# A change to a kernel

A Trainium2 kernel in raw Bass. Each change is traced through the code before it is run; then its result is given, and at the end why.

## The inputs

From the reference program:

~~~python
D_MODEL = 1024
BATCH = 1
SEQ = 512
DEPTH = 1
D_MIX = D_MODEL
D_HGRN = D_MIX // 2
HGRN_HEAD_DIM = 128
HGRN_HEADS = D_HGRN // HGRN_HEAD_DIM
HGRN_CHUNK = 64
D_ATTN = D_MIX - D_HGRN
ATTN_HEAD_DIM = 64
ATTN_HEADS = D_ATTN // ATTN_HEAD_DIM
DILATED_PATTERNS = ((128, 1), (512, 4), (2048, 16))
D_IN_PROJ = 4 * D_HGRN + 3 * D_ATTN
N_EXPERTS = 32
TOP_K = 4
D_EXPERT = D_MODEL
SWIGLU_ALPHA = 1.702
SWIGLU_LIMIT = 7.0
MOE_BLOCK = 128
NORM_EPS = 1e-6
kernel_name = 'hymba_hgrn2_dilated_moe_block'
_drawn_inputs = setup_inputs
def setup_inputs(seed: int = 0) -> dict:
    key = jax.random.key(seed)
    ks = jax.random.split(key, 16)
    f32 = jnp.float32
    nrm = lambda k, shape, scale: jax.random.normal(k, shape, f32) * scale
    return {
        'x': jax.random.normal(ks[0], (BATCH, SEQ, D_MODEL), f32),
        'norm1_g': 1.0 + nrm(ks[1], (DEPTH, D_MODEL), 0.02),
        'w_in': nrm(ks[2], (DEPTH, D_MODEL, D_IN_PROJ), D_MODEL ** -0.5),
        'hgrn_lb_logits': nrm(ks[3], (DEPTH + 1, D_HGRN), 0.5),
        'hgrn_norm_g': 1.0 + nrm(ks[4], (DEPTH, D_HGRN), 0.02),
        'attn_norm_g': 1.0 + nrm(ks[5], (DEPTH, D_ATTN), 0.02),
        'w_out': nrm(ks[6], (DEPTH, D_MIX, D_MODEL), D_MIX ** -0.5),
        'norm2_g': 1.0 + nrm(ks[7], (DEPTH, D_MODEL), 0.02),
        'router_w': nrm(ks[8], (DEPTH, D_MODEL, N_EXPERTS), D_MODEL ** -0.5),
        'router_b': nrm(ks[9], (DEPTH, N_EXPERTS), 0.01),
        'w_up': nrm(ks[10], (DEPTH, N_EXPERTS, D_MODEL, 2 * D_EXPERT), D_MODEL ** -0.5),
        'b_up': nrm(ks[11], (DEPTH, N_EXPERTS, 2 * D_EXPERT), 0.01),
        'w_down': nrm(ks[12], (DEPTH, N_EXPERTS, D_EXPERT, D_MODEL), D_EXPERT ** -0.5),
        'b_down': nrm(ks[13], (DEPTH, N_EXPERTS, D_MODEL), 0.01),
        'final_norm_g': 1.0 + nrm(ks[14], (D_MODEL,), 0.02),
    }
def setup_inputs(seed=0):
    import zlib
    import numpy as np
    out = dict(_drawn_inputs(seed))
    spreads = {}
    factors = {'hgrn_norm_g': 3.163, 'b_up': 8.0, 'b_down': 8.0, 'final_norm_g': 2.872}
    for name, (base, spread) in spreads.items():
        noise = np.random.default_rng([zlib.crc32(name.encode()), seed]).standard_normal(out[name].shape)
        drawn = base * np.exp(spread * noise) if base else spread * noise
        out[name] = __import__('jax').numpy.asarray(drawn.astype(out[name].dtype))
    for name, factor in factors.items():
        out[name] = (out[name] * factor).astype(out[name].dtype)
    return out
~~~

## The kernel

This version passes the check below. Parts that the changes do not touch are left out, as marked.

~~~python
import math
from contextlib import ExitStack
import numpy as np
import concourse.bass as bass
from concourse import mybir
F32 = mybir.dt.float32
F32R = mybir.dt.float32r
BF16 = mybir.dt.bfloat16
I32 = mybir.dt.int32
ALU = mybir.AluOpType
ACT = mybir.ActivationFunctionType
AX = mybir.AxisListType
P = 128
SEQ = 512
TT = SEQ // P
D = 1024
DK = D // P
HALF = D // 2
HH = 4
AH = 8
DH = HALF // AH
CH = 32
NCH = SEQ // CH
NE = 32
TOPK = 4
NF = 2 * D
# ... lines 27 to 31 left out
MAXX = 24
TURNS = ((0, 2), (2, 6), (6, MAXX))
NEG = -1e30
RAW = 18
UPC = DK
DNC = DK // 2
NC = UPC + DNC
LARGES = (NE - 4) // 2
STEP = P // 4
# ... lines 41 to 48 stand in the diff
AFTER = PEELED
OVER_PAIR = 3
FURTHER = -(-(SEQ + STEP) // BLK) - 1
def rank_of_slot():
    s = np.arange(STEP)
    inner = s // 4 + 8 * np.array([0, 2, 1, 3])[s % 4]
    return np.concatenate([inner + g * STEP for g in range(BIG)] + [np.arange(BLK, P)])
def shape_constants():
    p = np.arange(P)[:, None]
# ... lines 58 to 61 left out
    cols["before"] = (p < f) * 1.0
    cols["iota"] = np.broadcast_to(f, (P, P)) * 1.0
    blocks = []
    for delta in range(TT - 1, -1, -1):
        d = P * delta + p - f
        count = np.zeros((P, P))
        for window, dil in PATTERNS:
            count += (d >= 0) & (d % dil == 0) & (d // dil <= window // dil)
        blocks.append(np.where(count > 0, np.log(np.maximum(count, 1)) * DH ** 0.5, NEG))
# ... lines 71 to 83 left out
    at, where = 0, {}
# ... lines 85 to 88 left out
def hybrid_moe_block(nc, x, norm1_g, w_in, lb_logits, hgrn_g, attn_g, w_out, norm2_g, router_w,
# ... lines 90 to 94 left out
    normed_dram = nc.dram_tensor("normed_rows", (SEQ + P, D), F32, kind="Internal").ap()
    ctx = ExitStack()
    with ctx:
        sems = {}
        def S(name):
            if name not in sems:
                sems[name] = ctx.enter_context(nc.semaphore(name))
            return sems[name]
        top = [16512]
        def at(name, shape, dt=F32):
            size = int(np.prod(shape[1:])) * (2 if dt is BF16 else 4)
            t = nc.alloc_sbuf_tensor_at(name, shape, dt, offset=top[0])
            top[0] += -(-size // 32) * 32
            return t
        CW = where["slot_rank"][0]
        c0 = top[0]
        C = at("shape_consts", [P, CW])
        def cst(name):
            a, b = where[name]
            return C[:, a:b]
        ident, ones = cst("ident"), cst("ones")
        bias_up = at("bias_up_parts", [BIAS_ROWS, NF], BF16)
        bias_down = at("bias_down_quarters", [P, QUARTER])
# ... lines 118 to 125 stand in the diff
        rb_rows = at("rb_rows", [P, NE])
        shared = top[0]
        def over(name, shape, offset, dt=F32):
            return nc.alloc_sbuf_tensor_at(name, shape, dt, offset=offset)
        X = at("x_rows", [P, TT, D])
        ht0 = top[0]
        HT = at("h_T", [P, DK, SEQ])
        wb0 = top[0]
        Wb = at("w_buf", [P, 2, 2, HH, 512])
# ... lines 135 to 141 left out
        V = at("v_rows", [P, TT, HALF])
        AQ = at("aq_T", [P, 4, SEQ])
        AK = at("ak_T", [P, 4, SEQ])
        AV = at("av_rows", [P, TT, HALF])
        oa0 = top[0]
        OA = at("attn_rows", [P, TT, HALF])
# ... lines 148 to 170 left out
        XN = over("x_scaled", [P, TT, D], fk0)
        junk = over("x_sq", [P, D], g0)
        ZR = over("zero_rows", [P, D], hg0)
# ... lines 174 to 181 left out
        H2 = over("h2_rows", [P, TT, D], v0 + 16384)
        G2 = over("g2_rows", [P, D], oa0 + 4096)
# ... lines 184 to 188 left out
        LG = over("router_work", [P, 8, TT * NE], oa0)
# ... lines 190 to 193 left out
        raw = [pair_raw[n // 2][:, n % 2 * NF:(n % 2 + 1) * NF] for n in range(RAW)]
        assert fk0 + 24576 == g0 and g0 + 8192 == v0
        xg0 = v0 + 16384
        XG = over("gathered", [P, D], xg0)
        XQ = over("gathered_quarters", [P, BIG, QUARTER], xg0)
        xq = over("x_slots_turned", [P, BIG, DK, STEP], xg0 + 4096)
        xs = over("x_slots", [P, DK, BLK], xg0 + 4096)
        LN = over("lin", [P, BIG * 256], xg0 + 7168)
        GL = over("glu", [P, BIG, 256], xg0 + 7168)
        SG = over("sig", [P, BIG * 256], xg0 + 10240)
        As = over("a_slots", [P, 2 * DNC, BLK], xg0 + 13312)
        As_last = over("a_slots_last", [P, 2 * DNC, PAIR], xg0 + 4096)
        SELT_last = over("token_sel_last", [P, SEQ], xg0, F32R)
        YW = [over(f"y_wide_part{part}", [P, HALF], oa0 + part * 2048, F32R) for part in range(2)]
        YT = [over(f"y_third_part{part}", [P, 256], oa0 + 4096 + part * 1024, F32R) for part in range(2)]
        YP = [[over(f"y_part{part}_half{n}", [P, 256], oa0 + part * 2048 + n * 1024, F32R) for n in range(2)] for part in range(2)]
        YP_last = [[YT[part], over(f"y_last_part{part}", [P, 256], xg0 + 2048 + part * 1024, F32R)] for part in range(2)]
# ... lines 211 to 221 left out
        row_q = at("row_quarters", [P, BIG, NE], I32)
        IDXQ = at("gather_quarters", [P, BIG], I32)
# ... lines 224 to 232 left out
        tokens = over("token_numbers", [P, SEQ], spent)
        SELT = [over(f"token_sel{g}", [P, SEQ], (spent + 2048, sel0)[g], F32R) for g in range(2)]
# ... lines 235 to 237 left out
        GF = over("final_g_rows", [P, D], xg0 + 9216)
        squares = over("squares", [P, 2, TT, HALF], pair_at[OVER_PAIR + 2])
        YF = over("final_out", [P, TT, D], pair_at[OVER_PAIR + 1])
        PS = ctx.enter_context(nc.psum_tensor("psum", [P, 8, 512], F32))
# ... lines 242 to 275 left out
        def scored_in(h):
            pair, tiles = ((h + 2) // 2, (2, 3)) if h % 2 == 0 else ((h + 3) // 2, (0, 1))
            return ((2 * pair, 2 * pair + 1), tiles) if pair < AH // 2 else ((), ())
        def pair_scores(h):
            heads, tiles = scored_in(h)
            return [("qk", a, i) for i in tiles for a in heads]
        share_order = [n for half in range(2) for n in range(half, 2 * TT, 2)]
# ... lines 283 to 296 left out
        for i in range(TT):
            before = [("h2T", i - 1, n) for n in range(2) if i]
            places = [("pos",)] if i == TT - 1 else []
            jobs += [("x2", i, 0)] + before + places + [("x2", i, 1)]
# ... lines 301 to 310 left out
        def bank(*name):
            return PS[:, number[name] % 8, :]
# ... lines 313 to 330 left out
        U = PS[:, 0:BIG, :]
        T = PS[:, 6:8, :].rearrange("p b (k m) -> p (b k) m", m=P)
        Tflat = PS[:, 6:8, :].rearrange("p b f -> p (b f)")
        Uflat = PS[:, 0:BIG, :].rearrange("p b (m f t two) -> p (b m) t f two", m=2, t=4, two=2)
        Yflat = PS[:, 3:5, :].rearrange("p b f -> p (b f)")
        Yp2 = Yflat.rearrange("p (g f) -> p g f", f=256)
# ... lines 337 to 339 left out
        Yp_last = [PS[:, 2, 0:256], PS[:, 3, 0:256]]
        HALF_BANKS = [((4, 5), (6, 7)), ((0, 1), (2, 4))]
        raw_landed = [S(f"raw_landed{s}") for s in range(RAW // 2)]
        chunk_used = S("chunk_used")
# ... lines 344 to 351 left out
        y_high, y_low, token_sel, moved, added = S("y_high"), S("y_low"), S("token_sel"), S("moved"), S("added")
        order_ready, ids_ready = S("order_ready"), S("ids_ready")
        class Chunks:
            def __init__(self, reg, mul, off):
                self.reg, self.mul, self.off = reg, mul, off
            def count(self, n, extra=0):
                return self.reg * self.mul + (self.off + n + extra)
            def slot(self, n):
                return (self.off + n) % RAW
# ... lines 361 to 366 left out
        class FurtherChunks(Chunks):
            def slot(self, n):
                return 2 * OVER_PAIR + n
# ... lines 370 to 378 left out
        FIRST, SECOND, END = Chunks(0, 0, 0), step_chunks(1), step_chunks(NE)
# ... lines 380 to 397 left out
        def quarter(j):
            return slice(j * STEP, (j + 1) * STEP)
        def side(j):
            return slice(j * PAIR, (j + 1) * PAIR)
        block = ctx.enter_context(nc.Block())
        @block.sync
        def _(sp):
# ... lines 405 to 413 left out
            for c in range(4 * len(GORDER)):
# ... lines 415 to 419 left out
                if c == 6:
                    for n in range(3):
                        sp.dma_start(bias_raw[n * NE:(n + 1) * NE, :], b_up).then_inc(S("bias_in"), 16)
                    for j in range(4):
                        sp.dma_start(bias_down[quarter(j), :], b_down[:, j * QUARTER:(j + 1) * QUARTER]).then_inc(S("bias_down_in"), 16)
# ... lines 425 to 432 left out
            for half, name in enumerate(("w_hgrn", "w_attn")):
                for n in range(2):
                    src = w_out[half * HALF:(half + 1) * HALF, n * 512:(n + 1) * 512].rearrange("(k p) n -> p k n", p=P)
                    sp.dma_start(Wb[:, half, n, :, :], src).then_inc(S(f"{name}{n}"), 16)
                if half == 0:
                    sp.dma_start(X[:, :, :], xv).then_inc(S("x_again"), 16)
            def load_pair(q, n, m, e):
                kind, c = CHUNKS[n]
                if q.reused(m):
                    sp.wait_ge(chunk_used, q.left(m))
# ... lines 443 to 446 left out
                sp.dma_start(pair_raw[q.slot(m) // 2][:, :], src).then_inc(raw_landed[q.slot(m) // 2], 16)
# ... lines 448 to 456 left out
            sp.dma_start(G2[:, :], norm2_g.to_broadcast([P, D])).then_inc(S("g2_in"), 16)
# ... lines 458 to 485 left out
            for pair in range(2):
                m = UPC + 2 * pair
                sp.wait_ge(chunk_used, q.left(m))
                rows = w_down[bass.ds(e_down, 1), pair * HALF:(pair + 1) * HALF, :].rearrange("e (p t) n -> p (e t) n", t=4)
                for half in range(2):
                    sp.dma_start(raw[q.slot(m) + half].rearrange("p (t n) -> p t n", t=2), rows[:, 2 * half:2 * half + 2, :]
                                 ).then_inc(landing(q, m, pair, half), 16)
            for pair in range(2):
                m = 2 * pair
                sp.wait_ge(chunk_used, END.left(m))
                cols = slice(pair * HALF, (pair + 1) * HALF)
                for half in range(2):
                    rows = w_down[bass.ds(e_up, 1), half * HALF:(half + 1) * HALF, cols].rearrange("e (p t) n -> p (e t) n", t=4)
                    sp.dma_start(raw[END.slot(m) + half].rearrange("p (t n) -> p t n", t=4), rows
                                 ).then_inc(landing(END, m, 2 + pair, half), 16)
            sp.wait_ge(S("blocks_known"), 1)
            nx = sp.value_load(CNT[0:1, 0:1], min_val=0, max_val=len(TURNS))
# ... lines 503 to 517 left out
            with sp.If(nx > 0):
                more = sp.value_load(CNT[0:1, 1:2], min_val=0, max_val=MAXX)
                sp.wait_ge(chunk_used, more * NC + NC * NE)
# ... lines 521 to 526 left out
        def _(pool):
# ... lines 528 to 542 left out
            def gather(g, col):
                pool.sem_inc(S("rows_wanted"), 1)
                pool.tensor_copy(IDXG[0:BLK, 0:1], row_t[0:BLK, bass.ds(col, 1)]).then_inc(idxg_ready, 1)
# ... lines 546 to 578 left out
            nx = pool.value_load(CNT[0:1, 0:1], min_val=0, max_val=len(TURNS))
            with pool.If(nx < 1):
                pool.wait_ge(S("gf_in"), 16)
                for i in range(TT):
                    pool.wait_ge(added, ADDS - 2 * TT + i + 1)
                    pool.tensor_tensor(YF[:, i, 0:HALF], X[:, i, 0:HALF], GF[:, 0:HALF], ALU.mult).then_inc(S("first_scaled"), 1)
# ... lines 585 to 592 left out
        def hgrn_exps(act, h):
# ... lines 594 to 600 left out
            act.activation(KE[:, b, :], DD[:, :], ACT.Exp, scale=-1.0).then_inc(S("exps"), 1)
# ... lines 602 to 605 left out
        def _(act):
# ... lines 607 to 617 left out
            act.activation(XN[:, 2, :], X[:, 2, :], ACT.Copy, scale=r1[:, 2:3]).then_inc(S("xn_third"), 1)
            def w_high(c):
# ... lines 620 to 626 left out
                act.activation(dst, WPR[:, c % 2, :, :], ACT.Copy).then_inc(S("w_in_high"), 1)
# ... lines 628 to 630 left out
            for k in range(DK):
                full(act, "hT", k)
                act.activation(HX[:, k, :], bank("hT", k), ACT.Copy, scale=g1c[:, k:k + 1]).then_inc(S("h_high"), 1)
# ... lines 634 to 641 left out
            for h in range(HH):
                w_high(8 + h)
                full(act, "q", h)
                act.activation(Q[:, h, :], bank("q", h), ACT.Copy).then_inc(free_sem("q", h), 1)
# ... lines 646 to 653 left out
            for j in range(4):
                full(act, "v", j)
                act.activation(V[:, j, :], bank("v", j), ACT.Copy).then_inc(free_sem("v", j), 1)
            def projected(h, j):
# ... lines 658 to 661 left out
                else:
                    buf = {"aq": AQ, "ak": AK, "av": AV}[g]
                    act.activation(buf[:, j, :], bank(g, j), ACT.Copy).then_inc(free_sem(g, j), 1)
                if h + 1 < HH:
                    w_high(16 + 4 * h + j)
            def end_rows(h):
                full(act, "kdT", h)
                act.activation(KDT[:, h % 2, :, :], bank("kdT", h).rearrange("p (t m) -> p t m", m=P), ACT.Copy
                               ).then_inc(free_sem("kdT", h), 1)
            def exps(h):
                for i in range(TT):
                    act.wait_ge(S("neg_max"), max_number(h, i))
                    s, n = E[h % 3][:, EOFF[i]:EOFF[i] + P * (i + 1)], TT * (h % 4) + i
                    act.activation(s, s, ACT.Exp, bias=nmx[:, n:n + 1], scale=DH ** -0.5, accum_out=den[:, n:n + 1]
# ... lines 676 to 692 left out
            def probs_turned(h):
                for c in (0, 2):
# ... lines 695 to 698 left out
                    act.activation(PTs[:, h % 2, lo:hi], bank("pt", h, c)[:, 0:hi - lo], ACT.Copy
                                   ).then_inc(free_sem("pt", h, c), 1)
            probs_turned(0)
            for h in range(HH):
                freed(act, "gT", h)
                act.activation(GH[:, h, :], G[:, h, :], ACT.Copy).then_inc(S("g_high"), 1)
            for h in range(AH):
# ... lines 706 to 709 left out
                for m in range(4):
                    n, k = m // 2, m % 2 * 2
                    if W_HGRN_AFTER[m] == h:
                        act.wait_ge(S(f"w_hgrn{n}"), 16)
                        act.activation(WGH[:, n, k:k + 2, :], Wb[:, 0, n, k:k + 2, :], ACT.Copy).then_inc(S("w_hgrn_high"), 1)
                    if W_OUT_AFTER[m] == h:
# ... lines 716 to 721 left out
                        act.activation(WOH[:, n, k:k + 2, :], Wb[:, 1, n, k:k + 2, :], ACT.Copy).then_inc(S("w_out_high"), 1)
# ... lines 723 to 727 left out
            for j in range(4):
                full(act, "oT", j)
                act.activation(OTH[:, j, :], bank("oT", j), ACT.Copy, scale=agc[:, j:j + 1]).then_inc(S("attn_high"), 1)
            def silu(q, n, up_chunks_end):
                act.wait_ge(chunk_used, up_chunks_end)
# ... lines 733 to 735 left out
                act.activation(lin, Uflat[:, 0:2 * n, :, :, 1], ACT.Copy, bias=1.0 / ALPHA, scale=1.0 / ALPHA).then_inc(lin_ready, 1)
                act.activation(sig, Uflat[:, 0:2 * n, :, :, 0], ACT.Silu, scale=ALPHA).then_inc(u_free, 1)
            def expert_at(n):
                return act.value_load(ID[0:1, bass.ds(n, 1)], min_val=0, max_val=NE - 1)
            def y_highs(n, column):
                act.activation(YW[0][:, :], Y_wide, ACT.Copy, scale=gate_t[:, WIDE, bass.ds(column, 1)]).then_inc(y_high, 1)
                if n == BIG:
                    act.activation(YT[0][:, :], Y_third, ACT.Copy, scale=gate_t[:, THIRD, bass.ds(column, 1)]).then_inc(y_high, 1)
            def outputs(q, down_chunks_end):
                act.wait_ge(chunk_used, down_chunks_end)
                if q.nth:
                    act.wait_ge(moved, q.nth * 2)
                y_highs(q.n, expert_at(q.expert))
            def bias_row(buf, row, done):
                act.activation(buf[:, :], ones[0:BIAS_ROWS, 0:STEP], ACT.Copy, scale=row).then_inc(done, 1)
            def of_expert(e):
                return cst("expert_row")[0:BIAS_ROWS, bass.ds(e, 1)]
            def of_place(n):
                return ES[0:BIAS_ROWS, bass.ds(n, 1)]
            def moe_step(p, q, moved, n):
                if moved is not None:
                    outputs(moved, q.count(0))
                silu(p, n, q.count(UPC))
                bias_row(BSU, of_place(p + 1), bsu_ready)
            def router_half(i, n):
# ... lines 761 to 763 left out
                act.activation(H2T[:, i % 2, 4 * n:4 * n + 4, :], bank("h2T", i, n).rearrange("p (k m) -> p k m", m=P),
                               ACT.Copy).then_inc(free_sem("h2T", i, n), 1)
# ... lines 766 to 782 left out
            act.wait_ge(chunk_used, 1)
# ... lines 784 to 786 left out
            silu(0, groups(0), FIRST.count(UPC))
            act.wait_ge(S("gates_full"), 1)
            act.activation(GT[:, :], gates_T, ACT.Copy).then_inc(S("gates_turned"), 1)
            act.wait_ge(ids_ready, 1)
            moe_step(1, SECOND, None, groups(1))
            act.wait_ge(S("turn_gates"), 1)
            for p in range(2, PEELED):
                moe_step(p, step_chunks(p), Place(p - 2), groups(p))
            for p in range(AFTER, NE):
                moe_step(p, step_chunks(p), Place(p - 2), groups(p))
            act.wait_ge(S("blocks_known"), 1)
            nx = act.value_load(CNT[0:1, 0:1], min_val=0, max_val=len(TURNS))
            more = act.value_load(CNT[0:1, 1:2], min_val=0, max_val=MAXX)
            before, last_column = expert_at(NE - 2), expert_at(NE - 1)
# ... lines 801 to 814 stand in the diff
                        act.activation(squares[:, n, i, :], X[:, i, n * HALF:(n + 1) * HALF], ACT.Square, accum_out=sums[:, i:i + 1]
                                       ).then_inc(S("ssf"), 1)
                        if n and i == 1:
                            act.wait_ge(S("mean_eps"), 5 + TT)
                            root(act, r1[:, 0:2], ss1[:, 0:2])
                for i in range(TT):
                    if i == 1:
                        act.wait_ge(S("mean_eps"), 6 + TT)
                        root(act, r1[:, 2:4], ss1[:, 2:4])
# ... lines 824 to 829 stand in the diff
                        act.wait_ge(S("items_ready"), 1)
                        ex = act.value_load(CNT[0:1, bass.ds(j + MAXX, 1)], min_val=0, max_val=NE - 1)
                        bias_row(BSU, of_expert(ex), bsu_ready)
                        silu(j + NE, BIG, over_chunks(j).count(UPC))
                        act.wait_ge(chunk_used, over_chunks(j).count(NC))
                        act.wait_ge(moved, (j + NE) * 2)
                        y_highs(BIG, 0)
            with act.If(nx > 0):
                for i in range(TT):
# ... lines 839 to 844 left out
        def _(dve):
# ... lines 846 to 862 left out
            def row_scales(r):
                mean_eps(ss1[:, r], ss1[:, r], D)
# ... lines 865 to 957 left out
            def masked_max(h, tiles):
                for i in tiles:
# ... lines 960 to 1050 left out
            for h in range(AH):
                heads, tiles = scored_in(h)
# ... lines 1053 to 1107 left out
            def choose(t):
# ... lines 1109 to 1116 left out
                link(dve.tensor_scalar(same, top8[:, t, 0:TOPK], fourth, None, ALU.is_equal))
# ... lines 1118 to 1121 left out
            def slots_of(tiles):
                cols = slice(tiles[0] * NE, (tiles[-1] + 1) * NE)
                dve.wait_ge(S("selected"), tiles[-1] + 1)
                link(dve.scalar_tensor_tensor(LG[:, 5, cols], bank("pos")[:, cols], 1.0, LG[:, 2, cols], ALU.add, ALU.mult))
                for i in tiles:
                    dve.tensor_scalar(SEL[:, i, :], slot_rank[:, :], LG[:, 5, i * NE:i * NE + 1], -1.0, ALU.subtract, ALU.is_equal
# ... lines 1128 to 1163 left out
            def order_experts():
# ... lines 1165 to 1176 left out
                link(dve.tensor_scalar(perm[0:NE, :], cst("iota")[0:NE, 0:NE + 1], place, None, ALU.is_equal))
# ... lines 1178 to 1206 left out
            def block_offsets():
                experts = cst("iota")[:, 0:NE].unsqueeze(1).broadcast_to([P, MAXX, NE])
                link(dve.tensor_tensor(items[:, :, :], experts, spread(itf[:, :], NE), ALU.is_equal))
# ... lines 1210 to 1225 left out
            def make_sel(col, offset=None):
                for i in range(TT):
                    p_col = pos_t[:, i, bass.ds(col, 1)]
                    if offset is None:
                        ins = dve.tensor_scalar(SEL[:, i, :], cst("iota"), p_col, None, ALU.is_equal)
                    else:
                        ins = dve.tensor_scalar(SEL[:, i, :], cst("iota"), p_col, offset, ALU.subtract, ALU.is_equal)
                    ins.then_inc(sel_ready, 1)
            def gate_rows(src, cols):
                for n, group_in in enumerate(GROUP_IN):
                    for j, g in enumerate(group_in):
                        ins = dve.tensor_copy(gate_t[quarter(j), n, cols], src[quarter(g), :])
                return ins
            def token_rows(src, dump, cols):
                for n, group_in in enumerate(GROUP_IN):
                    for j, g in enumerate(group_in):
                        dve.tensor_scalar(slot_tok[quarter(j), n, cols], src[quarter(g), :], dump[quarter(g), :], None, ALU.add)
            def slot_rows(use, col):
                dve.wait_ge(t_full, use + 1)
                dump = cst("dump_row")[:, 0:1]
                dve.tensor_tensor(row_t[:, bass.ds(col, 1)], Tflat[:, 0:1], dump, ALU.add).then_inc(slot_ready, 1)
# ... lines 1247 to 1251 left out
            def turn_values():
                sel, pos = LG[:, 2, :], LG[:, 7, :]
                link(dve.tensor_scalar(pos, LG[:, 5, :], -1.0, None, ALU.add))
                link(dve.tensor_tensor_scan(LG[:, 4, :], cst("tile_go"), sel, 0.0, ALU.mult, ALU.add))
                link(dve.tensor_tensor(LG[:, 4, :], LG[:, 4, :], sel, ALU.mult))
                grid = TW.rearrange("p k t e -> p k (t e)")
                turn = cst("iota")[:, 1:1 + TOPK].unsqueeze(2).broadcast_to([P, TOPK, TT * NE])
                link(dve.tensor_tensor(grid, LG[:, 4, :].unsqueeze(1).broadcast_to([P, TOPK, TT * NE]), turn, ALU.is_equal))
# ... lines 1260 to 1267 left out
            def turn_sels():
                dve.tensor_tensor(TA.rearrange("p k t m -> p (k t) m"), slot_rank[:, 0:BLK].unsqueeze(1).broadcast_to([P, TOPK * TT, BLK]),
                                  spread(turn_pos, BLK), ALU.is_equal).then_inc(S("turn_sels"), 1)
            def turn_rows():
# ... lines 1272 to 1274 left out
                for g in range(BIG):
                    for j in range(4):
                        ins = dve.tensor_scalar(row_q[quarter(j), g, :], rows[quarter(g), 0:NE, 0], 4.0,
                                                cst("dump_quarter")[quarter(g), j:j + 1], ALU.mult, ALU.add)
# ... lines 1279 to 1281 left out
                for t in range(TT):
                    ins = dve.tensor_scalar(tokens[:, t * P:(t + 1) * P], cst("iota"), float(t * P), None, ALU.add)
# ... lines 1284 to 1287 left out
            def x_turned(p, up_chunks_end):
                dve.wait_ge(gathered, rows_before(p) * 16)
                dve.wait_ge(chunk_used, up_chunks_end)
# ... lines 1291 to 1306 left out
            def y_lows(highs, n, column):
                dve.wait_ge(y_high, highs + 1)
                ins = dve.scalar_tensor_tensor(YW[1][:, :], Y_wide, gate_t[:, WIDE, bass.ds(column, 1)], YW[0][:, :].bitcast(F32),
                                               ALU.mult, ALU.subtract)
                if n == BIG:
                    dve.wait_ge(y_high, highs + 2)
                    ins = dve.scalar_tensor_tensor(YT[1][:, :], Y_third, gate_t[:, THIRD, bass.ds(column, 1)], YT[0][:, :].bitcast(F32),
                                                   ALU.mult, ALU.subtract)
                ins.then_inc(y_low, 1)
            def token_sels(n, column):
                ins = dve.tensor_scalar(SELT[0][:, :], tokens[:, :], slot_tok[:, WIDE, bass.ds(column, 1)], None, ALU.is_equal)
                if n == BIG:
                    ins = dve.tensor_scalar(SELT[1][:, :], tokens[:, :], slot_tok[:, THIRD, bass.ds(column, 1)], None, ALU.is_equal)
                ins.then_inc(token_sel, 1)
            def add_tile(i, n):
                if n == BIG:
                    x_tile = X[:, i, :].rearrange("p (j f) -> p j f", j=4)
                    sums = PS[:, MOVE_BANK:MOVE_BANK + 4, i % 2 * 256:i % 2 * 256 + 256]
                else:
                    x_tile = X[:, i, :].rearrange("p (j f) -> p j f", j=2)
# ... lines 1327 to 1341 stand in the diff
                    if i % 2 == 0:
                        dve.wait_ge(moved, k * 2 + (i // 2 + 1))
                    add_tile(i, n)
            def expert_at(n):
                return dve.value_load(ID[0:1, bass.ds(n, 1)], min_val=0, max_val=NE - 1)
            def outputs(q):
                y_lows(q.highs, q.n, expert_at(q.expert))
                add_moved(q.nth, q.n)
            def moe_step(p, q, moved, before, n, n_next, also=()):
                if moved is not None:
                    outputs(moved)
                if p == NE - 1:
                    pair_sel(expert_at(before.expert), SELT[0])
                else:
                    token_sels(before.n, expert_at(before.expert))
                if n_next is not None:
                    x_turned(p + 1, q.count(UPC))
                swiglu(p, n)
                if n_next is None:
                    a_rows(p, n, As_last)
# ... lines 1362 to 1364 left out
                dve.wait_ge(chunk_used, q.count(NC))
                a_rows(p, n, As)
            slot_values()
            for i in range(TT):
                dve.tensor_scalar(SEL1[:, i, :], slot_rank[:, :], pos_t[:, i, 1:2], None, ALU.is_equal).then_inc(sel_ready, 1)
            dve.wait_ge(S("normed_out1"), 16)
            dve.wait_ge(t_full, X0 + 1)
            for g in range(BIG):
# ... lines 1373 to 1380 left out
            dve.wait_ge(chunk_used, FIRST.count(UPC))
# ... lines 1382 to 1386 left out
            a_rows(0, groups(0), As)
# ... lines 1388 to 1392 left out
                moe_step(p, step_chunks(p), Place(p - 2), Place(p - 1), groups(p), groups(p + 1) if p < NE - 1 else None)
            dve.wait_ge(S("blocks_known"), 1)
            dve.wait_ge(S("items_ready"), 1)
            nx = dve.value_load(CNT[0:1, 0:1], min_val=0, max_val=len(TURNS))
            last_column = expert_at(NE - 1)
            before_column = expert_at(NE - 2)
            for n in range(2):
                ins = pair_low(2, before_column, YP[1][n], Yp2[:, n, :], YP[0][n])
# ... lines 1401 to 1413 stand in the diff
                dve.wait_ge(S("ssf"), TT)
                link(dve.tensor_scalar(mean_half, ss_half, 1.0 / D, EPS, ALU.mult, ALU.add))
                def mean(n):
                    r = slice(2 * n, 2 * n + 2)
                    dve.wait_ge(S("ssf"), TT + 2 * n + 2)
                    dve.scalar_tensor_tensor(ss1[:, r], ss1[:, r], 1.0 / D, mean_half[:, r], ALU.mult, ALU.add).then_inc(S("mean_eps"), 1)
                def scale(i):
                    dve.scalar_tensor_tensor(YF[:, i, HALF:], X[:, i, HALF:], r1[:, i:i + 1], GF[:, HALF:], ALU.mult, ALU.mult
# ... lines 1422 to 1429 left out
                scale(0)
                mean(1)
                scale(1)
                final_root(1)
                scale(2)
                scale(3)
            def finish():
                dve.wait_ge(S("gf_in"), 16)
                for n in range(TT // 2):
                    r = slice(2 * n, 2 * n + 2)
                    dve.wait_ge(S("ssf"), 2 * n + 2)
                    mean_eps(ss1[:, r], ss1[:, r], D)
# ... lines 1442 to 1446 left out
            with dve.If(nx < 1):
                finish_halves()
            link_count[0], roots[0] = links, rooted
            for turn, (first, end) in enumerate(TURNS):
                with dve.If(nx > turn):
                    with dve.Fori(first, end) as j:
                        ex = dve.value_load(CNT[0:1, bass.ds(j + MAXX, 1)], min_val=0, max_val=NE - 1)
                        make_sel(ex, block_off[:, bass.ds(j, 1)])
                        slot_rows(j * 2 + OVER, 0)
                        x_rows(j * 2 + (OVER + 1), BIG)
                        swiglu(j + NE, BIG)
                        a_rows(j + NE, BIG, As)
                        token_sels(BIG, 0)
                        y_lows(j * 2 + HIGHS, BIG, 0)
                        add_moved(j + NE, BIG)
                        dve.wait_ge(added, j * TT + (ADDS + TT))
            link_count[0], roots[0] = links, rooted
            with dve.If(nx > 0):
                finish()
        @block.tensor
        def _(pe):
# ... lines 1468 to 1518 left out
            def scores(heads, tiles):
                for i in tiles:
# ... lines 1521 to 1557 left out
            def hgrn_outputs(h):
# ... lines 1559 to 1562 left out
                for i in range(TT):
                    pe.matmul(o[:, i, :], A[:, b, i, :], V[:, i, h * P:(h + 1) * P], start=(i == 0), stop=False,
                              skip_group_check=True)
                for c in range(1, NCH):
                    r = slice(c % 4 * CH, (c % 4 + 1) * CH)
                    ins = pe.matmul(o[r, c // 4, :], QB[:, b, c * CH:(c + 1) * CH], ST[:, c, :], start=False, stop=(c == NCH - 1),
                                    skip_group_check=True)
# ... lines 1570 to 1579 left out
            def hgrn_share(n):
                i, half = n // 2, n % 2
                pe.wait_ge(S("g_low"), HH)
                pe.wait_ge(S("w_hgrn_low"), 2 * half + 2)
                o = begin("xa", n)
                for first, rows, w_rows in ((True, GH, WGH[:, half, :, :]), (False, GH, WOL[:, 0, half, :, :]),
                                            (False, GLo, WGH[:, half, :, :])):
                    for k in range(HH):
                        ins = pe.matmul(o, rows[:, k, i * P:(i + 1) * P], w_rows[:, k, :], start=(first and k == 0),
                                        stop=(rows is GLo and k == HH - 1))
                ins.then_inc(full_sem("xa", n), 1)
            def probs_turned(h):
                pe.wait_ge(S("probs"), TT * (h + 1))
                for c, tiles in enumerate(((0,), (1, 3), (2,))):
                    o = begin("pt", h, c)
                    for kt in tiles:
                        for i in range(kt, TT):
                            a = KB[kt] - KB[tiles[0]] + (i - kt) * P
# ... lines 1598 to 1658 left out
            def places(t):
                o = begin("pos") if t == 0 else bank("pos")
                counts_of = o[:, 0:(TT + 1) * NE].rearrange("p (t e) -> p t e", e=NE)
                sel = LG[:, 2, t * NE:(t + 1) * NE]
                pe.wait_ge(S("selected"), t + 1)
                pe.matmul(counts_of[:, t, :], cst("before"), sel, start=(t == 0), stop=False, skip_group_check=True)
                ins = pe.matmul(counts_of[:, t + 1:, :], ones, sel.unsqueeze(1).broadcast_to([P, TT - t, NE]), start=False,
                                stop=(t == TT - 1), skip_group_check=True)
# ... lines 1667 to 1680 left out
            def first_rows(i):
                pe.wait_ge(sel_ready, i + 1)
                pe.wait_ge(S("h2_rows"), i + 1)
                for g in range(BIG):
                    for j in range(4):
                        ins = pe.matmul(Xp[quarter(j), g, :], SEL[:, i, quarter(g)], H2[:, i, j * QUARTER:(j + 1) * QUARTER],
                                        start=(i == 0 and g % 2 == 0), stop=(i == TT - 1), skip_group_check=True)
# ... lines 1688 to 1696 left out
            def select(n, use, col):
                pe.wait_ge(sel_ready, n * TT + TT)
                pe.wait_ge(t_free, use)
                for i in range(TT):
                    ins = pe.matmul(Tflat[:, 0:2], SEL[:, i, :], vals_t[:, i, bass.ds(col, 1), :].rearrange("p a b -> p (a b)"),
# ... lines 1702 to 1709 left out
            def turns():
# ... lines 1711 to 1717 left out
                for i in range(TT):
                    for j in range(4):
                        ins = pe.matmul(gates_T[quarter(j), i * P:(i + 1) * P], vals_t[:, i, 0:NE, 1], ident, start=True, stop=True)
# ... lines 1721 to 1741 left out
            def up_bias_products(n):
                for g in range(n):
                    for j in range(4):
                        pe.matmul(U[quarter(j), g, :], BSU[:, :], up_columns(bias_up, j), start=True, stop=False)
            def up_chunk(q, c, n, turned=False):
                if c % 2 == 0:
                    pe.wait_ge(raw_landed[q.slot(c) // 2], q.landed(c))
                w = raw[q.slot(c)]
                for g in range(n):
                    slots = xq[:, g, c, :] if turned else xs[:, c, quarter(g)]
                    for j in range(4):
                        ins = pe.matmul(U[quarter(j), g, :], slots, up_columns(w, j), start=False, stop=(c == UPC - 1))
                ins.then_inc(chunk_used, 1)
            def down_biases(turn):
                for i in (2 * turn, 2 * turn + 1):
                    for j in range(4):
                        pe.matmul(PS[:, MOVE_BANK + j, i % 2 * 256:i % 2 * 256 + 256], GT[quarter(j), i * P:(i + 1) * P],
                                  bias_down[quarter(j), :], start=(i % 2 == 0), stop=False, skip_group_check=True)
            def down_chunk(q, m, c, n):
                if c % 2 == 0:
                    pe.wait_ge(raw_landed[q.slot(m) // 2], q.landed(m))
                w = raw[q.slot(m)]
                for h in range(2):
                    first, last = c + h == 0, c == DNC - 1 and h == 1
                    for j in range(2):
                        at_w = h * D + j * HALF
                        ins = pe.matmul(Y_wide[side(j), :], As[:, 2 * c + h, 0:PAIR], w[:, at_w:at_w + HALF], start=first, stop=last)
                    if n == BIG:
                        for j in range(4):
                            at_w = h * D + j * 256
                            ins = pe.matmul(Y_third[quarter(j), :], As[:, 2 * c + h, PAIR:BLK], w[:, at_w:at_w + 256],
                                            start=first, stop=last)
                ins.then_inc(chunk_used, 1)
            def half_landed(q, m, pair, half):
                if half == 0:
                    pe.wait_ge(S(f"half_landed{pair}"), 16)
                else:
                    pe.wait_ge(raw_landed[q.slot(m) // 2], q.landed(m))
            def pair_chunk(q, m, c):
# ... lines 1781 to 1812 stand in the diff
                for i in (2 * turn, 2 * turn + 1):
                    tile, cols = slice(i * P, (i + 1) * P), slice(i % 2 * 256, i % 2 * 256 + 256)
                    for part in range(2):
                        if n == BIG:
                            for w in range(2):
                                for j in range(2):
                                    pe.matmul(PS[:, MOVE_BANK + 2 * j + w, cols], SELT[0][side(j), tile], YW[part][side(j), w * 256:w * 256 + 256],
                                              start=(first and i % 2 + part == 0), stop=False, skip_group_check=True)
                            for j in range(4):
                                ins = pe.matmul(PS[:, MOVE_BANK + j, cols], SELT[1][quarter(j), tile], YT[part][quarter(j), :],
                                                start=False, stop=(part == 1), skip_group_check=True)
                        else:
                            for j in range(2):
                                ins = pe.matmul(PS[:, MOVE_BANK + 2 * (i % 2) + j, :], SELT[0][side(j), tile], YW[part][side(j), :],
                                                start=(part == 0), stop=(part == 1))
                ins.then_inc(moved, 1)
            def move(k, turn, n, adds):
                if turn == 0:
                    pe.wait_ge(token_sel, k + 1)
# ... lines 1832 to 1842 left out
            def moe_step(p, q, moved, n_before, n, n_next):
# ... lines 1844 to 1848 left out
                for c in range(UPC):
                    up_chunk(q, c, n, p > 1)
                    if moved is not None and c in (2, 5):
                        move(moved.nth, c // 3, moved.n, moved.nth * TT)
                if moved is None:
                    pe.wait_ge(S("turn_gates"), 1)
                else:
                    pe.wait_ge(y_low, moved.nth + 1)
                    if n_before == BIG:
                        pe.wait_ge(added, moved.nth * TT + TT)
                pe.wait_ge(a_turned, p)
                for c in range(DNC):
# ... lines 1861 to 1876 left out
            turns()
            moe_step(1, SECOND, None, groups(0), groups(1), groups(2))
            for p in range(2, PEELED):
                moe_step(p, step_chunks(p), Place(p - 2), groups(p - 1), groups(p), groups(p + 1))
            for p in range(AFTER, NE):
                moe_step(p, step_chunks(p), Place(p - 2), groups(p - 1), groups(p), groups(p + 1) if p < NE - 1 else None)
            pe.wait_ge(a_turned, NE)
            last_chunk(0, 0)
            pe.wait_ge(token_sel, NE - 1)
# ... lines 1886 to 1912 stand in the diff
                with pe.If(nx > turn):
                    with pe.Fori(first, end) as j:
                        pe.wait_ge(S("items_ready"), 1)
                        ex = pe.value_load(CNT[0:1, bass.ds(j + MAXX, 1)], min_val=0, max_val=NE - 1)
                        q = over_chunks(j)
                        pe.wait_ge(added, j * TT + ADDS)
                        select(j + 2, j * 2 + OVER, ex)
                        x_transposed(j + (rows_before(NE - 1) + 1), j * 2 + (OVER + 1), BIG)
                        pe.wait_ge(bsu_ready, j + NE + 2)
                        up_bias_products(BIG)
                        pe.wait_ge(t_free, j * 2 + (OVER + 2))
                        for c in range(UPC):
                            up_chunk(q, c, BIG)
                        pe.wait_ge(a_turned, j + NE + 1)
                        for c in range(DNC):
                            down_chunk(q, UPC + c, c, BIG)
                        for turn in range(2):
                            move(j + NE, turn, BIG, j * TT + ADDS)
def kernel(**inputs):
# ... lines 1932 to 1940 left out
    out = nc.dram_tensor("out", (1, SEQ, D), F32, kind="ExternalOutput").ap()
# ... lines 1942 to 1944 left out
~~~

## The check

Each version is built for the chip and then run in the instruction-level simulator with its race detector on. The run must end, and the outputs must be finite and agree with the reference within bounds. A version can fail by a data race, a semaphore race, a deadlock, NaN or inf, wrong values, a read of memory that it has not written, or a refusal by the build. The simulator fills memory that was never written with NaN and refuses most reads of bytes that still belong to an earlier tile.

## Change 1, to the kernel above

~~~diff
--- before.py
+++ after.py
@@ -41,8 +41,8 @@
 BIG, LESS = 3, 2
 BLK = BIG * STEP
 PAIR = LESS * STEP
-WIDE, SPLIT, THIRD = range(3)
-GROUP_IN = ((0, 1, 0, 1), (0, 0, 1, 1), (2, 2, 2, 2))
+WIDE, THIRD = range(2)
+GROUP_IN = ((0, 1, 0, 1), (2, 2, 2, 2))
 BIAS_ROWS = 3 * NE
 QUARTER = D // 4
 PEELED = 28
@@ -118,8 +118,8 @@
         pos_t = at("pos_t", [P, TT, NE + 2])
         vals_t = at("vals_t", [P, TT, NE + 2, 2])
         row_t = at("row_t", [P, 2], I32)
-        slot_tok = at("slot_tokens", [P, BIG, NE + 2])
-        gate_t = at("gate_t", [P, BIG, NE + 2])
+        slot_tok = at("slot_tokens", [P, len(GROUP_IN), NE + 2])
+        gate_t = at("gate_t", [P, len(GROUP_IN), NE + 2])
         block_off = at("block_off", [P, MAXX])
         small = at("small", [P, 336])
         CNT = at("counts_i", [P, 2 * MAXX + 8], I32)
@@ -801,14 +801,15 @@
             act.wait_ge(chunk_used, END.count(0))
             act.wait_ge(moved, (NE - 2) * 2)
             for n in range(2):
-                act.activation(YP[0][n][:, :], Yp2[:, n, :], ACT.Copy, scale=gate_t[:, SPLIT, bass.ds(before, 1)]).then_inc(S("late_high"), 1)
+                act.activation(YP[0][n][:, :], Yp2[:, n, :], ACT.Copy, scale=gate_t[:, WIDE, bass.ds(before, 1)]).then_inc(S("late_high"), 1)
+            def last_highs():
+                for n in range(2):
+                    act.wait_ge(chunk_used, END.count(2 * n + 2))
+                    act.activation(YP_last[0][n][:, :], Yp_last[n], ACT.Copy, scale=gate_t[:, WIDE, bass.ds(last_column, 1)]
+                                   ).then_inc(S("late_high"), 1)
             with act.If(nx < 1):
                 act.activation(warm[:, 1:2], warm[:, 0:1], ACT.Sqrt).then_inc(S("tables"), 1)
-            for n in range(2):
-                act.wait_ge(chunk_used, END.count(2 * n + 2))
-                act.activation(YP_last[0][n][:, :], Yp_last[n], ACT.Copy, scale=gate_t[:, SPLIT, bass.ds(last_column, 1)]
-                               ).then_inc(S("late_high"), 1)
-            with act.If(nx < 1):
+                last_highs()
                 for n, sums in enumerate((ss_half, ss1)):
                     for i in range(TT):
                         act.wait_ge(added, ADDS - (2 - n) * TT + i + 1)
@@ -824,6 +825,8 @@
                     act.wait_ge(S("first_scaled"), i + 1)
                     act.wait_ge(S("final_root"), i // 2 + 1)
                     act.activation(YF[:, i, 0:HALF], YF[:, i, 0:HALF], ACT.Copy, scale=r1[:, i:i + 1]).then_inc(S("out_first"), 1)
+            with act.If(nx > 0):
+                last_highs()
             for turn, (first, end) in enumerate(TURNS):
                 with act.If(nx > turn):
                     with act.Fori(first, end) as j:
@@ -1327,15 +1330,19 @@
                     sums = PS[:, MOVE_BANK + 2 * (i % 2):MOVE_BANK + 2 * (i % 2) + 2, :]
                 dve.tensor_tensor(x_tile, x_tile, sums, ALU.add).then_inc(added, 1)
             def add_half(n, i):
+                if i < TT - 1:
+                    dve.wait_ge(S("half_moved"), n * (TT - 1) + i + 1)
+                else:
+                    dve.wait_ge(moved, NE * 2 - 2 + 2 * n)
                 banks = HALF_BANKS[n][i // 2]
                 x_half = X[:, i, n * HALF:(n + 1) * HALF].rearrange("p (j f) -> p j f", j=2)
                 moved_half = PS[:, banks[0]:banks[1] + 1:banks[1] - banks[0], i % 2 * 256:i % 2 * 256 + 256]
                 dve.tensor_tensor(x_half, x_half, moved_half, ALU.add).then_inc(added, 1)
             def pair_sel(column, sel):
-                dve.tensor_scalar(sel[:, :], tokens[:, :], slot_tok[:, SPLIT, bass.ds(column, 1)], None, ALU.is_equal).then_inc(token_sel, 1)
+                dve.tensor_scalar(sel[:, :], tokens[:, :], slot_tok[:, WIDE, bass.ds(column, 1)], None, ALU.is_equal).then_inc(token_sel, 1)
             def pair_low(late_highs, column, low, products, high):
                 dve.wait_ge(S("late_high"), late_highs)
-                return dve.scalar_tensor_tensor(low[:, :], products, gate_t[:, SPLIT, bass.ds(column, 1)], high[:, :].bitcast(F32),
+                return dve.scalar_tensor_tensor(low[:, :], products, gate_t[:, WIDE, bass.ds(column, 1)], high[:, :].bitcast(F32),
                                                 ALU.mult, ALU.subtract)
             def add_moved(k, n):
                 for i in range(TT):
@@ -1401,13 +1408,11 @@
             ins.then_inc(y_low, 1)
             pair_sel(last_column, SELT_last)
             pair_low(3, last_column, YP_last[1][0], Yp_last[0], YP_last[0][0]).then_inc(S("first_low"), 1)
-            dve.wait_ge(moved, NE * 2 - 2)
             add_half(0, 0)
             add_half(0, 1)
             pair_low(4, last_column, YP_last[1][1], Yp_last[1], YP_last[0][1]).then_inc(y_low, 1)
             add_half(0, 2)
             add_half(0, 3)
-            dve.wait_ge(moved, NE * 2)
             for i in range(TT):
                 add_half(1, i)
             def finish_halves():
@@ -1781,32 +1786,29 @@
                 half_landed(q, m, c // 2, c % 2)
                 for h in range(2):
                     for n in range(2):
-                        for g in range(LESS):
-                            for j in range(2):
-                                at_w = h * D + n * HALF + j * 256
-                                ins = pe.matmul(Yp2[quarter(2 * g + j), n, :], As[:, 2 * c + h, quarter(g)], raw[q.slot(m)][:, at_w:at_w + 256],
-                                                start=(c + h + n == 0), stop=(c == DNC - 1 and h == 1), skip_group_check=True)
+                        for j in range(2):
+                            at_w = h * D + n * HALF + j * 256
+                            ins = pe.matmul(Yp2[side(j), n, :], As[:, 2 * c + h, 0:PAIR], raw[q.slot(m)][:, at_w:at_w + 256],
+                                            start=(c + h + n == 0), stop=(c == DNC - 1 and h == 1), skip_group_check=True)
                 ins.then_inc(chunk_used, 1)
             def last_chunk(n, half):
                 m = 2 * n + half
                 half_landed(END, m, 2 + n, half)
                 for t in range(4):
-                    for g in range(LESS):
+                    for j in range(2):
+                        at_w = t * HALF + j * 256
+                        ins = pe.matmul(Yp_last[n][side(j), :], As_last[:, 4 * half + t, :], raw[END.slot(m)][:, at_w:at_w + 256],
+                                        start=(half + t == 0), stop=(half == 1 and t == 3))
+                ins.then_inc(chunk_used, 1)
+            def move_half(n, tiles, sel, parts, first):
+                for i in tiles:
+                    for part in range(2):
                         for j in range(2):
-                            at_w = t * HALF + j * 256
-                            ins = pe.matmul(Yp_last[n][quarter(2 * g + j), :], As_last[:, 4 * half + t, quarter(g)],
-                                            raw[END.slot(m)][:, at_w:at_w + 256], start=(half + t == 0), stop=(half == 1 and t == 3))
-                ins.then_inc(chunk_used, 1)
-            def move_half(n, phase, sel, parts, first):
-                for i in range(2):
-                    for part in range(2):
-                        for q in ((0, 1, 2, 3), (2, 3, 0, 1))[phase]:
-                            pair = (q // 2 + phase) % 2
-                            tile = 2 * pair + i
-                            ins = pe.matmul(PS[:, HALF_BANKS[n][pair][q % 2], i * 256:(i + 1) * 256],
-                                            sel[quarter(q), tile * P:(tile + 1) * P], parts[part][quarter(q), :],
-                                            start=(first and phase + i + part == 0),
-                                            stop=(not first and phase == 1 and part == 1), skip_group_check=True)
+                            ins = pe.matmul(PS[:, HALF_BANKS[n][i // 2][j], i % 2 * 256:i % 2 * 256 + 256], sel[side(j), i * P:(i + 1) * P],
+                                            parts[part][side(j), :], start=(first and i % 2 + part == 0), stop=(not first and part == 1),
+                                            skip_group_check=True)
+                    if not first and i < TT - 1:
+                        ins.then_inc(S("half_moved"), 1)
                 return ins
             def move_turn(turn, n, first):
                 pe.sem_inc(S("moves_begun"), 1)
@@ -1886,27 +1888,18 @@
             pe.wait_ge(y_low, NE - 1)
             pe.wait_ge(added, ADDS - 2 * TT)
             pe.sem_inc(S("moves_begun"), 1)
-            move_half(0, 0, SELT[0], (YP[0][0], YP[1][0]), True).then_inc(S("crossed"), 1)
+            move_half(0, (0, 1), SELT[0], (YP[0][0], YP[1][0]), True)
             last_chunk(0, 1)
-            pe.wait_ge(S("crossed"), 1)
-            move_half(0, 1, SELT[0], (YP[0][0], YP[1][0]), True).then_inc(moved, 1)
+            move_half(0, (2, 3), SELT[0], (YP[0][0], YP[1][0]), True).then_inc(moved, 1)
             last_chunk(1, 0)
             pe.wait_ge(token_sel, NE)
             pe.wait_ge(S("first_low"), 1)
-            pe.wait_ge(moved, NE * 2 - 3)
-            move_half(0, 0, SELT_last, (YP_last[0][0], YP_last[1][0]), False).then_inc(S("crossed"), 1)
-            pe.wait_ge(S("crossed"), 2)
-            move_half(0, 1, SELT_last, (YP_last[0][0], YP_last[1][0]), False).then_inc(moved, 1)
+            move_half(0, range(TT), SELT_last, (YP_last[0][0], YP_last[1][0]), False).then_inc(moved, 1)
             last_chunk(1, 1)
             pe.wait_ge(added, ADDS - 2 * TT + 2)
-            move_half(1, 0, SELT[0], (YP[0][1], YP[1][1]), True).then_inc(S("crossed"), 1)
-            pe.wait_ge(S("crossed"), 3)
-            move_half(1, 1, SELT[0], (YP[0][1], YP[1][1]), True).then_inc(moved, 1)
+            move_half(1, range(TT), SELT[0], (YP[0][1], YP[1][1]), True).then_inc(moved, 1)
             pe.wait_ge(y_low, NE)
-            pe.wait_ge(moved, NE * 2 - 1)
-            move_half(1, 0, SELT_last, (YP_last[0][1], YP_last[1][1]), False).then_inc(S("crossed"), 1)
-            pe.wait_ge(S("crossed"), 4)
-            move_half(1, 1, SELT_last, (YP_last[0][1], YP_last[1][1]), False).then_inc(moved, 1)
+            move_half(1, range(TT), SELT_last, (YP_last[0][1], YP_last[1][1]), False).then_inc(moved, 1)
             pe.wait_ge(S("blocks_known"), 1)
             nx = pe.value_load(CNT[0:1, 0:1], min_val=0, max_val=len(TURNS))
             for turn, (first, end) in enumerate(TURNS):
~~~

### Trace

1. The hunks in order.
- `SPLIT` goes and `THIRD` becomes 1; `GROUP_IN` keeps two rows.
- `slot_tok` and `gate_t` shrink to two planes.
- ScalarE: `SPLIT` becomes `WIDE`; `last_highs()` moves into the two branches on `nx`.
- VectorE: `add_half` waits per tile on the new semaphore `half_moved`, or on `moved` for tile 3; `pair_sel` and `pair_low` read `WIDE`; two waits on `moved` go.
- TensorE: `pair_chunk`, `last_chunk` and `move_half` use 64-row sides; `crossed` and two waits on `moved` go.

2. Do the new rows agree with the `WIDE` plane? `Yp2[side(j), n, :]` takes `As[:, 2 * c + h, 0:PAIR]`, 64 slots that are groups 0 and 1. Partitions 0-31 hold group 0, 32-63 group 1, 64-95 group 0 and 96-127 group 1. `GROUP_IN[0]` is `(0, 1, 0, 1)`. The gate and token columns match, and columns `j * 256` go to side j. `As_last` is [P, 8, 64], so its whole last dim is the same 64 slots. `gate_rows` and `token_rows` enumerate `GROUP_IN`, so planes 0 and 1 are filled. Left-out lines could still name `SPLIT`; the printed ones do not.

3. Are the start flags of the products right? `Yp2` n=0 and n=1 are the two halves of bank 3. At c=h=n=0, j=0 starts quadrants 0-1 and j=1 starts quadrants 2-3. The n=1 matmuls then find clear bits and overwrite, and later ones add. `Yp_last[n]` starts each side once, at `half + t == 0`, in bank 2 or 3. Correct.

4. Start flags of `move_half`, n=0, first call. Tile 0, part 0 starts banks 4 (j=0) and 5 (j=1); part 1 adds; tile 1 has `i % 2 + part` = 1, so it overwrites clear columns 256:512. Tile 2 starts banks 6 and 7. The last call never starts and adds. For n=1 the banks are 0,1 and 2,4, with the same result.

5. Does the loss of `crossed` let two row tiles meet in one bank? The contraction is now rows 0-63 (j=0) or 64-127 (j=1), and j picks the bank. For n=0, banks 4 and 6 see only j=0, and 5 and 7 only j=1. For n=1, banks 0 and 2 see j=0, and 1 and 4 see j=1. Bank 4 changes side between the halves, but `pe.wait_ge(added, ADDS - 2 * TT + 2)` stands between: tiles 0 and 1 of half 0 have been added by then, so their matmuls have completed. Within one row tile, matmuls complete in program order by the Trainium skill's TensorE page. The removed block is covered.

6. Semaphore counts. Before the tail `moved` is (32-2)*2 = 60. The half 0 calls bring 61 and 62, the half 1 calls 63 and 64. `add_half(0, 3)` waits for 62 and `add_half(1, 3)` for 64. `half_moved` rises by 3 in each last call: thresholds 1, 2, 3 for n=0 and 4, 5, 6 for n=1. All are reachable, and tile 3 carries only the `moved` increment.

7. Could the moved `last_highs()` deadlock? With nx < 1 ScalarE runs it right after the Sqrt warm-up, before any wait on `added`; with nx > 0 it runs before the first turn. One branch runs, so `late_high` ends at 4. VectorE `pair_low(3)` needs `chunk_used` from `last_chunk(0, 1)`, which waits on nothing later. `pair_low(4)` needs `last_chunk(1, 1)`, which comes after the half 0 move, itself needing `first_low` only. No cycle shows.

8. Now `add_half(0, 0)`. It waits `half_moved` >= 1, then reads
`PS[:, banks[0]:banks[1] + 1:..., i % 2 * 256:...]`, which is banks 4 and 5, columns 0:256, all 128 partitions. The increment sits on tile 0's last matmul (part 1, j=1) of `move_half(0, range(TT), SELT_last, ...)`. What does TensorE do next? Tile 1: four matmuls of 256 columns, into `HALF_BANKS[0][0][j]`, banks 4 and 5 again, columns 256:512. Is there a wait between the tiles? The loop body has none; `then_inc` does not hold TensorE.

9. Is VectorE kept away by something else? Ahead of `add_half(0, 0)` it runs `pair_low(3)`, whose `first_low` TensorE waits for before that call. So VectorE is already parked on the semaphore when tile 0 ends, and it reads banks 4 and 5 while tile 1 is written there. The columns are disjoint, but the Trainium skill's PSUM page says a TensorE write and a VectorE read of one bank and quadrant collide even at disjoint columns, and that accesses must be guarded by bank. The old line `dve.wait_ge(moved, NE * 2 - 2)` waited for the whole call; it is gone.

10. Other tiles. `add_half(0, 1)` waits for 2: TensorE is then on banks 6 and 7, so it is clear. `add_half(0, 2)` comes after `pair_low(4)`, which needs `last_chunk(1, 1)` to have completed, after all four tiles; clear. Half 1: `add_half(1, 0)` waits for 4 and reads banks 0 and 1 while tile 1 is written there, and `add_half(1, 2)` waits for 6 and reads 2 and 4 while tile 3 is written there. Those are the same fault. The non-tail `add_moved` waits for a two-tile turn, which keeps banks apart.

11. Could ScalarE also meet TensorE? `last_highs` n=0 reads bank 2 after `chunk_used` count 2, while TensorE works on banks 6, 7 and 3; n=1 reads bank 3 after count 4, while TensorE writes 0, 1, 2 and 4. Bank 2 is rewritten only after `first_low`. Clear.

12. Weighing. Layout, flags, counts and branches hold. What remains is the per-tile release of a bank that two tiles share: nothing orders VectorE's read of banks 4 and 5 against tile 1's matmuls, and it is met first in half 0. Values would stay right if only bytes were compared, since the columns are disjoint, so a pass is possible where the detector ignores banks. The forecast is a PSUM bank conflict.

Verdict before the run: it fails with a data race (chance of passing: 36 in 100).

### Result

The version failed with a data race.

~~~text
PsumBankConflict: PSUM bank conflict (core 0): DVE READ(psum) and the earlier PE WRITE(psum) both use PSUM bank 4, partitions 0-31, and nothing orders them: the earlier instruction is PE instruction #6675 and engine DVE is only synchronized with PE instructions through #6672.
Prior Instruction I-15470 :  PE Matmult out=[dt.float32@psum_set+2304:[[4096, 128], [1, 256]]] in=[dt.float32r@y_third_part1_137_set:[[256, 64], [1, 256]], dt.float32r@token_sel_last_133_set+128:[[512, 64], [1, 128]]] start_tensor_calc=False stop_tensor_calc=True tile_size=(64, 128) tile_position=(0, 0) 
Current Instruction I-7458 : DVE TensorTensor wait:S[half_moved]>=1 out=[dt.float32@x_rows_61_set:[[4096, 128], [1, 512]]] in=[dt.float32@x_rows_61_set:[[4096, 128], [1, 512]], dt.float32@psum_set+2048:[[4096, 128], [512, 2], [1, 256]]] op=AluOpType.add  update:S[added]++1
~~~

## Trying a fix

Steps 8 and 9 found it; step 10 names the same slip in half 1. PE #6675 is tile 1's part 1, j=0 matmul (`psum_set+2304`, bank 4); `half_moved` >= 1 covers only #6672, tile 0's last. One repair is to release both tiles of a bank pair together.

~~~diff
--- before.py
+++ after.py
@@ -1331,6 +1331,6 @@
                 dve.tensor_tensor(x_tile, x_tile, sums, ALU.add).then_inc(added, 1)
             def add_half(n, i):
-                if i < TT - 1:
-                    dve.wait_ge(S("half_moved"), n * (TT - 1) + i + 1)
+                if i < TT // 2:
+                    dve.wait_ge(S("half_moved"), n + 1)
                 else:
                     dve.wait_ge(moved, NE * 2 - 2 + 2 * n)
@@ -1808,5 +1808,5 @@
                                             parts[part][side(j), :], start=(first and i % 2 + part == 0), stop=(not first and part == 1),
                                             skip_group_check=True)
-                    if not first and i < TT - 1:
+                    if not first and i == TT // 2 - 1:
                         ins.then_inc(S("half_moved"), 1)
                 return ins
~~~

`half_moved` now rises once per last call, on tile 1's final matmul, to 1 and then 2. Tiles 0 and 1 wait for `n + 1`; tiles 2 and 3 wait for `moved` at 62 or 64. Each bank pair is finished before VectorE reads it, in both halves, and no new wait cycle arises. The remaining risk is a fault hidden behind this one, in the dropped `crossed` waits or in left-out lines that use the reshaped planes. A pass is likely. Chance of passing: 88 in 100.

The patched version passed the check.

The pass confirms that releasing tiles 0 and 1 together removes the reported conflict; it was not run on a chip. The patch cures the fault: the increment now follows the call's last matmul into the banks that tiles 0 and 1 share. It gives up the per-tile release, but keeps the 64-row sides and the removal of `crossed`. The same edits mend half 1, which no run tested alone. The printed code shows no further place to mend.

## Why change 1 failed

The deciding rule is the Trainium skill's, on its PSUM page: two engines must not use one bank and quadrant at once, disjoint columns included. Before the change VectorE waited for whole calls, on `moved` at `NE * 2 - 2` and, for the second half, at `NE * 2`.

The kernel could go wrong on a chip: the page measured a TensorE write against a VectorE read raising `PSUM_COLLISION`, with colliding reads mostly wrong (this kernel on a chip: not run).

The trace in hindsight. The forecast was right, and steps 8 and 9 decided it.

Step 10 has a false clause: the `add_moved` turn "keeps banks apart". For `BIG` and for the other size alike, each two-tile turn fills all four banks from `MOVE_BANK`, so both turns use the same banks. Only waits separate them, and the body of `move` that would use `adds` is partly left out.

Step 10's second fault, at `add_half(1, 0)` and `add_half(1, 2)`, follows from the printed code, but no run reported it; the patched version has neither.

Step 12's doubt whether "the detector ignores banks" is settled: it reports disjoint columns. Step 7 says the half 0 move needs `first_low` only. It also waits with `pe.wait_ge(token_sel, NE)`, which `pair_sel(last_column, SELT_last)` raises before `pair_low(3, ...)`, so its finding of no cycle stands.

Step 2 left unseen uses of `SPLIT` open. The patched version built and passed, so no left-out line that was executed needs that name.

To carry over. When a wait for a whole PSUM move is split into per-tile waits, check which tiles share a bank: every matmul into the bank and quadrants that the other engine reads must be ordered against the read, not only those into the columns read. It must either be covered by an increment that the reading engine has waited for ahead of the read, directly or through another engine's wait (as for `add_half(0, 2)` in step 10), or wait until the read has completed.
